# A change to a kernel

A Trainium2 kernel in raw Bass. Each change is traced through the code before it is run; then its result is given, and at the end why.

## The inputs

From the reference program:

~~~python
D_MODEL = 1024
BATCH = 1
SEQ = 512
DEPTH = 1
HEAD_DIM = 64
MIX_WIDTH = D_MODEL
ATTN_WIDTH = MIX_WIDTH // 2
FOURIER_WIDTH = MIX_WIDTH - ATTN_WIDTH
N_FOURIER_GROUPS = FOURIER_WIDTH // HEAD_DIM
N_Q_HEADS = ATTN_WIDTH // HEAD_DIM
Q_PER_KV = 4
N_KV_HEADS = N_Q_HEADS // Q_PER_KV
KV_WIDTH = N_KV_HEADS * HEAD_DIM
IN_PROJ_WIDTH = FOURIER_WIDTH + ATTN_WIDTH + 2 * KV_WIDTH
WINDOW = 128
BLOCK = 128
N_BUCKETS = 32
MAX_DISTANCE = 128
N_EXPERTS = 16
CAPACITY_FACTOR = 2
D_EXPERT = 1024
N_ADA = 6
EPS = 1e-6
DEPTH_2 = 2
BLOCK_Q = 128
NORM_EPS = 1e-6
MLA_HEADS = 8
MLA_Q_RANK = 256
MLA_KV_RANK = 128
MLA_NOPE = 64
MLA_ROPE = 32
MLA_V = 64
ROPE_BASE = 10000.0
DIFF_HEADS = 4
DIFF_QK = 64
DIFF_V = 2 * DIFF_QK
DIL_CONFIGS = ((128, 1), (512, 4), (2048, 16))
DIL_GROUPS = len(DIL_CONFIGS)
DIL_HEADS_PER_GROUP = 4
SB_HEADS = 4
D_FF = 2816
CONV_WIDTH = 3
EVEN_IN = sum(EVEN_SPLITS)
EVEN_OUT = MLA_HEADS * MLA_V + DIFF_HEADS * DIFF_V
SB_QKV = SB_HEADS * HEAD_DIM
def setup_inputs(seed=0):
    out = dict(first_inputs(seed))
    for name, value in second_inputs(seed + 1).items():
        if name != "x":
            out[name + "_2"] = value
    return out
def setup_inputs(seed=0):
    import zlib
    import numpy as np
    out = dict(_drawn_inputs(seed))
    spreads = {}
    factors = {'norm_mix_g': 8.0,
     'norm_ffn_g': 5.161,
     'b_fourier': 2.827,
     'q_norm_g': 8.0,
     'k_norm_g': 8.0,
     'sink': 8.0,
     'ev_cq_g_2': 6.716,
     'ev_ckv_g_2': 3.635,
     'ev_lam_k2_2': 34.176,
     'ffn_conv_b_2': 16.749,
     'ev_lam_q1_2': 8.0,
     'ev_lam_k1_2': 8.0,
     'ev_lam_q2_2': 5.296,
     'ev_subln_g_2': 8.0,
     'ev_post_g_2': 6.221,
     'od_pre_g_2': 5.303,
     'od_post_g_2': 6.708,
     'ffn_pre_g_2': 3.275,
     'ffn_post_g_2': 4.685}
    for name, (base, spread) in spreads.items():
        noise = np.random.default_rng([zlib.crc32(name.encode()), seed]).standard_normal(out[name].shape)
        drawn = base * np.exp(spread * noise) if base else spread * noise
        out[name] = __import__('jax').numpy.asarray(drawn.astype(out[name].dtype))
    for name, factor in factors.items():
        out[name] = (out[name] * factor).astype(out[name].dtype)
    return out
~~~

## The kernel

This version passes the check below. Parts that the changes do not touch are left out, as marked.

~~~python
import math
from contextlib import ExitStack
import numpy as np
import concourse.bass as bass
from concourse import mybir
F32 = mybir.dt.float32
F32R = mybir.dt.float32r
ALU = mybir.AluOpType
ACT = mybir.ActivationFunctionType
AX_X = mybir.AxisListType.X
P = 128
S = 512
TT = S // P
D = 1024
DT = D // P
HD = 64
# ... lines 17 to 26 left out
LAM_INIT = 0.8 - 0.6 * math.exp(-0.3 * 0)
# ... lines 28 to 35 left out
RING = 6
SLAB = 2048
ADA_C = 6 * D // SLAB
VEC_GROUPS = [
# ... lines 40 to 49 left out
    for g, group in enumerate(VEC_GROUPS):
        r = 0
        for name, n, off in group:
# ... lines 53 to 116 left out
def build(nc, t, out, CONST_AT):
    VEC = vec_columns()
    with ExitStack() as ctx:
# ... lines 120 to 122 left out
        def sem(name):
            if name not in sems:
                sems[name] = ctx.enter_context(nc.semaphore(name))
            return sems[name]
        def alias(name, shape, before=0, dtype=F32R):
# ... lines 128 to 135 left out
        xT = sb("xT", [P, DT, S])
# ... lines 137 to 139 left out
        vec = sb("vec", [P, len(VEC_GROUPS) * P])
# ... lines 141 to 158 left out
        bank = [ctx.enter_context(nc.psum_tensor(f"bank{i}", [P, S], F32)) for i in range(8)]
# ... lines 160 to 164 left out
        ident, ones, head_ones = cst("ident"), cst("ones"), cst("head_ones")
        rel, causal = cst("rel"), cst("causal")
        ymix = hT
        def col(name, i=0):
            return vec[:, VEC[name] + i:VEC[name] + i + 1]
        class Area:
            def __init__(self, at=0):
                self.at = at
            def take(self, *shape):
                n = int(np.prod(shape))
# ... lines 175 to 177 left out
                if len(shape) == 1:
                    return v
                names = "abcd"[:len(shape)]
                return v.rearrange(f"p ({' '.join(names)}) -> p {' '.join(names)}",
                                   **{x: s for x, s in zip(names, shape)})
        eps_col = small[:, 0:1]
        silu_0 = vec[:, (len(VEC_GROUPS) - 1) * P + 16:(len(VEC_GROUPS) - 1) * P + 16 + 3 * DT].rearrange("p (k r) -> p k r", r=3)
        qg_col, kg_col = small[:, 1:2], small[:, 2:3]
        neg_lam = small[:, 11:12]
        lam_t = small[:, 12:20]
        sink_b = small[:, 20:28]
        st_max, st_neg, st_den, st_rec = (small[:, 28 + 8 * i:36 + 8 * i].rearrange("p (u r) -> p u r", r=2) for i in range(4))
        subln_g = small[:, 60:61]
# ... lines 191 to 195 left out
        vec_row = a.take(len(VEC_GROUPS), P)
        lam_b = a.take(4, HD)
        lam_p = a.take(2, HD)
        mod_row = a.take(ADA_C, S)
        ADA_BANK = [0, 6]
# ... lines 201 to 281 left out
        u_ff = a.take(2, 2, S)
        assert a.at == LOW_FF
        out_ff = a.take(DT, S)
        slabs = []
# ... lines 286 to 299 stand in the diff
        def slab_view(g):
            n = slot_of(g)
            if n < RING:
                return ring[:, n, :]
            if n in HIGH_SLOTS:
                return moe_high[:, n - HIGH_SLOTS[0], :]
            if n in TAIL_SLOTS:
                at = MOE_TAIL + SLAB * (n - TAIL_SLOTS[0])
# ... lines 308 to 310 left out
        def plan(pieces, used, count):
            g = len(slabs)
            n = slot_of(g)
# ... lines 314 to 316 left out
            before_in_slot[g], slot_holds[n] = slot_holds[n], g
            return g
        shape_of = {}
        def viewed(words, shape):
            g = len(slabs)
            shape_of[g] = (words, shape)
            return shape(slab_view(g)[:, 0:words])
        def plan_cols(w, c0, n, used, count):
            kt = w.shape[0] // P
# ... lines 326 to 328 left out
        def plan_rows(w, k0, nk, used, count):
            n = w.shape[1]
# ... lines 331 to 333 left out
        def loaded(eng, g):
            eng.wait_ge(slot_loaded[slot_of(g)], loaded_at[g])
# ... lines 336 to 339 left out
        def halves(g):
            n = split_slabs.index(g)
            words, shape = shape_of[g]
            return shape(w_high[:, n % 2, 0:words]), shape(ring_low[:, slot_of(g), 0:words])
# ... lines 344 to 348 left out
        def split_act(act, n):
# ... lines 350 to 357 left out
            act.activation(w_high[:, n % 2, 0:words], slab_view(g)[:, 0:words], ACT.Copy).then_inc(sem("split_high"), 1)
        def split_dve(dve, n):
# ... lines 360 to 362 left out
            dve.tensor_tensor(ring_low[:, slot_of(g), 0:words], slab_view(g)[:, 0:words], w_high[:, n % 2, 0:words].bitcast(F32),
                              ALU.subtract).then_inc(sem("split_low"), 1)
        w_ada = t["w_ada"][0]
        ada_w = []
        def plan_ada(c):
            for k in range(DT):
                v = slab_view(len(slabs))
                ada_w.append((plan([(v, w_ada[P * k:P * k + P, SLAB * c:SLAB * c + SLAB])], sem("ada_used"), len(ada_w) + 1), v))
# ... lines 371 to 387 left out
        for j in range(4):
            v = slab_view(len(slabs)).rearrange("p (k n) -> p k n", k=DT)
            cs = slice(256 * j, 256 * j + 256)
# ... lines 391 to 396 left out
        MOE_0 = len(slabs)
# ... lines 398 to 407 left out
            return x[0][2 * pair + e, k0 * 2 * P:(k0 + 1) * 2 * P, :].rearrange("(k p) n -> p k n", p=P)
        GU_BANK = (3, 0)
        SCATTER_BANK = (2, 7)
        LAST_SCATTER_BANK = (4, 5, 6, 7)
# ... lines 412 to 418 stand in the diff
            v = slab_view(len(slabs)).rearrange("p (k n) -> p k n", k=2)
            moe_w.append((plan([(v, moe_source(m // 24, m % 24))], sem("moe_used"), m + 1), v))
        late_slots += sorted(range(RING), key=lambda n: slot_holds[n])
        high_free = [slot_holds[n] - MOE_0 + 1 for n in HIGH_SLOTS]
# ... lines 423 to 458 left out
        class Unit:
            def __init__(self, kind, segs, vals, out, pair, lead=0):
                self.kind, self.segs, self.vals, self.out, self.pair, self.lead = kind, segs, vals, out, pair, lead
                self.width = sum(w for _, w in segs)
                rows = (0,) if kind == "minus" else (0, 1)
                self.chunks = [(r, j, min(4, len(vals) - j)) for r in rows for j in range(0, len(vals), 4)]
# ... lines 465 to 501 left out
        class Attention:
            def __init__(self, units, scale, s, pt, out_banks, ahead, before, copy_own):
# ... lines 504 to 508 left out
                self.seg_end = self.seg0 + sum(len(u.segs) for u in units)
                self.chunk0 = before.chunk_end if before else 0
                self.chunk_end = self.chunk0 + sum(len(u.chunks) for u in units)
                self.late0 = before.late_end if before else 0
                self.late_end = self.late0 + sum(u.kind == "late" for u in units)
                self.bufs = s.shape[1]
            def segs(self, u):
                return self.seg0 + sum(len(x.segs) for x in self.units[:u])
            def turned(self, u):
                return sem("att_turned"), self.chunk0 + sum(len(x.chunks) for x in self.units[:u + 1])
# ... lines 519 to 522 left out
            def out(self, u):
                late = sum(x.kind == "late" for x in self.units[:u + 1])
# ... lines 525 to 527 left out
            def last(self, kind):
                return max(u for u, x in enumerate(self.units) if x.kind == kind)
# ... lines 530 to 533 left out
        def attention_pe(pe, att, after_scores=None):
            units, s = att.units, att.s
            n, u0 = len(units), att.first
            for step in range(n + 1 + att.ahead):
                if step < n:
                    u = step
                    for c, (seg, w) in enumerate(units[u].segs):
# ... lines 541 to 543 left out
                        for r, (q, k, _) in enumerate(seg):
# ... lines 545 to 581 left out
        def attention_act(act, att):
            units, s = att.units, att.s
            n, u0 = len(units), att.first
            def exponents(u):
                act.wait_ge(sem("att_max"), u0 + u + 1)
                w = units[u].lead + units[u].width
                for r in range(2):
                    row = s[:, u % att.bufs, r, 0:w]
                    act.activation(row, row, ACT.Exp, bias=st_neg[:, u % 4, r:r + 1], accum_out=st_den[:, u % 4, r:r + 1])                       .then_inc(sem("att_exp"), 1)
            def turned(u):
                at = att.turned(u - 1)[1] if u else att.chunk0
                for c, (r, j0, m) in enumerate(units[u].chunks):
# ... lines 594 to 596 left out
                    act.activation(att.pt[u % 2][r][:, P * j0:P * (j0 + m)],
                                   bank[TURN_BANKS[(at + c - att.chunk0) % 2]][:, 0:P * m], ACT.Copy).then_inc(sem("att_pt"), 1)
            def out(u):
                o = bank[att.out_banks[u % len(att.out_banks)]]
                act.wait_ge(*att.multiplied(u))
                if units[u].kind == "late":
                    act.activation(spread_rec[:, u % 2, :], o[:, P:2 * P], ACT.Copy).then_inc(sem("att_spread"), 1)
                else:
                    act.activation(units[u].out, o[:, 0:P], ACT.Copy).then_inc(sem("att_out"), 1)
# ... lines 606 to 614 left out
        def attention_dve(dve, mark, att, before_unit=None):
# ... lines 616 to 619 left out
            for step in range(n + 3):
# ... lines 621 to 653 left out
                if 0 <= v < n and units[v].kind != "late":
# ... lines 655 to 657 left out
                    if x.kind == "minus":
# ... lines 659 to 661 left out
                        dve.scalar_tensor_tensor(p0, p1, rec[:, 1:2], p0, ALU.mult, ALU.add).then_inc(sem("att_probs"), 2)
# ... lines 663 to 684 left out
        def wide_step(name, what):
            (at,) = [e for e, steps in WIDE_STEPS.items() if what in steps[name]]
            steps = WIDE_STEPS[at]
            return sem(at), sum(len(steps[n]) for n in WIDE[:WIDE.index(name)]) + steps[name].index(what) + 1
# ... lines 689 to 704 left out
        def rms_root(act, name, norms, n):
            act.wait_ge(sem("norm_summed"), BEFORE[name][0] + sum(len(x[0]) for x in norms[:n + 1]))
# ... lines 707 to 728 left out
        def wide_square(act, name, k, x):
            act.activation(squared(name, k), x, ACT.Square).then_inc(sem("wide_squared"), 1)
        def wide_part(act, name):
            act.wait_ge(*wide_step(name, "second"))
            act.activation(WIDE_PART, bank[SUM_BANK][:, :], ACT.Copy).then_inc(wide_step(name, "part")[0], 1)
# ... lines 734 to 739 left out
        def wide_keep(act, name):
            act.wait_ge(*wide_step(name, "spread"))
            act.activation(root[:, :], bank[SPREAD_BANK][:, :], ACT.Copy).then_inc(wide_step(name, "kept")[0], 1)
        def wide_sum(pe, name, ks):
            pe.wait_ge(sem("wide_squared"), DT * WIDE.index(name) + ks[-1] + 1)
# ... lines 745 to 749 left out
        def token_sums(pe, name, last):
            pe.wait_ge(*wide_step(name, "part"))
# ... lines 752 to 754 left out
            if last:
                pe.wait_ge(sem("wide_squared"), DT * WIDE.index(name) + DT)
# ... lines 757 to 792 left out
        def gain_x_act(act, name, ready, gain, behind=0):
            root_table(act)
            for k in range(DT + behind):
                if k < DT:
                    act.wait_ge(*ready(k))
                    act.activation(h_high[:, k, :], xT[:, k, :], ACT.Copy, scale=gain(k)).then_inc(sem("x_gained"), 1)
# ... lines 799 to 881 left out
        def start_pe(pe, banks, tiles, kts, after=None):
# ... lines 883 to 893 left out
        def tokens(gv, src, i, c0, n):
            g, v = gv
            kt = v.shape[1]
# ... lines 897 to 899 left out
        def split_features(g, low, pick, kt=DT):
            hi, lo = halves(g)
            p = [x for k in range(kt) for x in three(pick(hi, k), pick(lo, k), h_high[:, k, :], low[:, k, :])]
            return (g, [x[0] for x in p], [x[1] for x in p], pick(hi, 0).shape[-1], S)
        def split_columns(gv, low, c0, n=P):
            return split_features(gv[0], low, lambda v, k: v[:, k, c0:c0 + n])
        def split_tokens(gv, low, i, c0, n):
            hi, lo = halves(gv[0])
            t = slice(P * i, P * i + P)
            p = [x for k in range(DT) for x in three(hi[:, k, c0:c0 + n], lo[:, k, c0:c0 + n], h_high[:, k, t], low[:, k, t])]
            return (gv[0], [x[1] for x in p], [x[0] for x in p], P, n)
        def copy_out(eng, name, i, nb, o, m, w, scale=1.0):
            eng.wait_ge(sem(f"{name}_done"), i + 1)
            src = bank[i % nb][0:m, 0:w]
            eng.activation(o, src, ACT.Copy, scale=scale).then_inc(sem(f"{name}_copied"), 1)
# ... lines 915 to 962 left out
        def sb_log_act(act, h):
# ... lines 964 to 970 left out
            act.activation(t, t, ACT.Exp, scale=-1.0).then_inc(sem("sb_small"), 1)
            act.wait_ge(sem("sb_small"), h + 1)
            act.activation(t, t, ACT.Ln, bias=1.0).then_inc(sem("sb_log"), 1)
        def sb_exp_act(act, h):
            act.wait_ge(sem("sb_sum"), h + 1)
            act.activation(sb_a[h % 2], sb_a[h % 2], ACT.Exp).then_inc(sem("sb_exp"), 1)
        def sb_out_act(act, h):
            act.wait_ge(sem("sb_pv"), h + 1)
            act.activation(half(ymix, h)[:, 2 + h // 2, :], bank[4][0:HD, :], ACT.Copy).then_inc(sem("sb_out"), 1)
        def sb_keep_dve(dve, link, h):
# ... lines 981 to 984 left out
            for kt in range(TT):
                o = dve.scalar_tensor_tensor(sb_part(lb, kt), bank[kt][:, 0:S - P * kt], 0.0, sb_part(t, kt), ALU.min, ALU.subtract)
            link(o)
            for kt in range(TT):
                o = dve.tensor_tensor(sb_part(lk, kt), sb_part(lb, kt), bank[kt][:, 0:S - P * kt], ALU.subtract)
            link(o)
# ... lines 991 to 994 left out
        def sb_sum_dve(dve, h):
            if h >= 2:
                dve.wait_ge(sem("sb_pv"), h - 1)
            for kt in reversed(range(TT)):
                dve.wait_ge(sem("sb_after"), TT * h + TT - kt)
                o = dve.tensor_tensor(sb_part(sb_a[h % 2], kt), bank[4 + kt][:, 0:S - P * kt], sb_part(sb_lb[h % 2], kt), ALU.add)
# ... lines 1001 to 1010 left out
        def ff_high_act(act, i, k):
# ... lines 1012 to 1014 left out
            act.activation(ff_half(k)[0], ff[:, k, :], ACT.Copy).then_inc(sem("ff_high"), 1)
        def ff_low_dve(dve, i, k):
            dve.wait_ge(sem("ff_high"), FT * i + k + 1)
            dve.tensor_tensor(ff_half(k)[1], ff[:, k, :], ff_half(k)[0].bitcast(F32), ALU.subtract).then_inc(sem("ff_low"), 1)
        def down_halves(i, half, slab):
            for j in range(FT // 2):
                for k in (2 * j + 2, 2 * j + 3):
                    if k < FT:
                        half(k)
# ... lines 1024 to 1029 stand in the diff
            def load(g):
                pieces, _, _ = slabs[g]
                if before_in_slot[g] is not None:
                    _, used, count = slabs[before_in_slot[g]]
                    sp.wait_ge(used, count)
# ... lines 1035 to 1050 stand in the diff
                load(g)
            for g in range(MOE_0 + MOE_N, len(slabs)):
                load(g)
            for i in range(TT):
                for j in range(2):
                    sp.wait_ge(sem("y_ready"), 2 * i + j + 1)
                    sp.dma_start(out[0][P * i:P * i + P, S * j:S * j + S], x_tok[:, i, S * j:S * j + S]).then_inc(sem("y_stored"), 16)
            sp.wait_ge(sem("y_stored"), 16 * 2 * TT)
        @block.gpsimd
        def _(pool):
            for o, name in ((qg_col, "q_norm_g"), (kg_col, "k_norm_g")):
                for b in range(2):
                    pool.dma_start(o[HD * b:HD * b + HD], t[name].rearrange("a n -> n a")).then_inc(sem("gain_loaded"), 16)
            pool.dma_start(subln_g, t["ev_subln_g_2"].rearrange("a n -> n a")).then_inc(sem("gain_loaded"), 16)
# ... lines 1065 to 1073 stand in the diff
            pool.dma_start(wf[0:HD].rearrange("c (g d) -> c g d", g=8), t["w_fourier"][0].rearrange("g c d -> c g d"))\
                .then_inc(sem("wf_loaded"), 16)
            pool.dma_start(relb[0:N_BUCKETS], t["rel_bias"]).then_inc(sem("relb_loaded"), 16)
            pool.wait_ge(sem("bias_stored"), 16)
# ... lines 1078 to 1080 left out
            pool.wait_ge(sem("four_copied"), TT)
            pool.wait_ge(sem("mask_row"), 1)
            pool.memset(mod_row[:, 1:ADA_C, :], 0.0).then_inc(sem("rest_zero"), 1)
            pool.dma_start(w_rt, t["w_router"][0].rearrange("(k p) e -> p k e", p=P)).then_inc(sem("router_loaded"), 16)
# ... lines 1085 to 1100 stand in the diff
            wide_sum(pe, "mix", range(4))
            wide_sum(pe, "mix", range(4, DT))
            token_sums(pe, "mix", False)
            pe.wait_ge(sem("silu_c"), 1)
            pe.wait_ge(sem("silu_zero"), 1)
            def ada_slab(m):
                loaded(pe, ada_w[m][0])
                c, k = divmod(m, DT)
                row = silu_0[:, k, (1, 1, 0)[c]:(2, 3, 2)[c]]
                for j in range(TT):
                    mm = pe.matmul(bank[ADA_BANK[c > 0]][32 * j:32 * j + row.shape[1], :], row,
                                   ada_w[m][1][:, S * j:S * j + S], start=(m in (0, DT)), stop=(m in (DT - 1, 3 * DT - 1)))
# ... lines 1113 to 1118 stand in the diff
                mm.then_inc(sem("ada_turned"), 1)
            for m in range(DT):
# ... lines 1121 to 1129 stand in the diff
                    pe.matmul(bank[5][0:N_HEADS, :], relb[0:N_BUCKETS + 1, :], cst("bucket")[0:N_BUCKETS + 1, :], start=True,
                              stop=True).then_inc(sem("bias_sum"), 1)
                if QK_AT < i <= QK_AT + len(NORM_QK):
                    rms_sum(pe, "qk", NORM_QK, i - QK_AT - 1)
# ... lines 1134 to 1173 left out
            def turn_x(k):
# ... lines 1175 to 1177 left out
                for i in range(TT):
                    mm = pe.transpose(bank[4 + k % 2][:, P * i:P * i + P], xT[:, k, P * i:P * i + P], ident)
                mm.then_inc(sem("htok_turned"), 1)
            def route(k):
# ... lines 1182 to 1184 left out
                for i in range(TT):
                    mm = pe.matmul(bank[7][:, N_EXP * i:N_EXP * i + N_EXP], xT[:, k, P * i:P * i + P], w_rg[:, k, :],
# ... lines 1187 to 1219 left out
            for i in range(TT):
                mm = pe.transpose(bank[5][0:N_EXP, P * i:P * i + P], aff[:, i, :], ident)
            mm.then_inc(route_step("aff_turned")[0], 1)
            pe.wait_ge(*route_step("rank_ready"))
            for i in range(TT):
                mm = pe.transpose(bank[4][:, N_EXP * i:N_EXP * i + N_EXP], rank[0:N_EXP, P * i:P * i + P],
                                  ident[0:N_EXP, 0:N_EXP])
# ... lines 1227 to 1236 left out
            def turn_x_pe(i, j):
                pe.wait_ge(sem("xrow_copied"), 2 * i + j + 1)
                for k in range(4):
                    mm = pe.transpose(bank[X_BANK[j]][:, P * k:P * k + P], x_rows[:, S * j + P * k:S * j + P * k + P], ident)
                mm.then_inc(sem("x_turned_e"), 1)
            def turn_pick_pe(i):
                pe.wait_ge(sem("scattered"), i * DT)
                pe.wait_ge(sem("hot_ready"), i + 1)
                for tt in range(TT):
                    mm = pe.transpose(bank[6][:, P * tt:P * tt + P], hot[:, tt, :], ident)
# ... lines 1247 to 1369 left out
            def ffn_pe(i):
# ... lines 1371 to 1374 left out
                for n, (g, st, mv, _, _) in enumerate(up_tiles):
# ... lines 1376 to 1384 left out
                for j, (g, _) in enumerate(down):
                    ready_pe(pe, g)
                    hi, lo = halves(g)
                    for k2 in range(2):
# ... lines 1389 to 1391 left out
                        for m in DOWN_ORDER:
# ... lines 1393 to 1395 left out
                            c = slice(P * m, P * m + P)
                            for n, (w, x) in enumerate(three(hi[:, k2, c], lo[:, k2, c], x_hi, x_lo)):
# ... lines 1398 to 1432 left out
            def turn_tokens(src, i, banks):
                for j in range(2):
                    for k in range(4):
                        mm = pe.transpose(bank[banks[j]][:, P * k:P * k + P], src[:, 4 * j + k, P * i:P * i + P], ident)
                return mm
            pe.wait_ge(sem("down_copied"), DT + 5)
            for i in range(2):
                turn_tokens(xT, i, X_TOKEN_BANK[i]).then_inc(sem("x_last_turned"), 1)
            token_sums(pe, "fpost1", True)
            pe.wait_ge(sem("down_copied"), 2 * DT)
            for i in range(TT):
# ... lines 1444 to 1447 left out
                turn_tokens(out_ff, i, OUT_TOKEN_BANK[i % 2]).then_inc(sem("y_turned"), 1)
                if i + 2 < TT:
                    pe.wait_ge(sem("x_last_copied"), 2 * (i + 1))
# ... lines 1451 to 1497 stand in the diff
                    act.dma_start(bias_dram, bias_row[0:N_HEADS]).then_inc(sem("bias_stored"), 16)
                if QK_AT <= i < QK_AT + len(NORM_QK):
                    act.wait_ge(sem("in1_copied"), i + 1)
# ... lines 1501 to 1503 left out
            for h in range(N_HEADS):
                act.wait_ge(sem("bias_flipped"), h + 1)
                act.activation(bias1[:, h, :], bank[4 + h % 2][:, 0:3 * P], ACT.Copy).then_inc(sem("bias_copied"), 1)
            act.wait_ge(sem("chan_zero"), 1)
            act.wait_ge(sem("chan_done"), 1)
            for c in range(2):
                w = bank[4 + c][0:HD, :].rearrange("p (f b d) -> p f b d", b=2, d=HD)
                for b in range(2):
                    act.activation(chan_w[HD * b:HD * b + HD, c, :, HD * b:HD * b + HD], w[:, :, b, :], ACT.Copy)\
                       .then_inc(sem("chan_copied"), 1)
            for i in range(2 * TT):
                f, odd = divmod(i, 2)
                act.wait_ge(sem("dft_done"), i + 1)
                act.activation(seq_dft[:, :, f, odd:HALF + 2:2], bank[i % 4][:, 0:2 * DFT_W].rearrange("p (c n) -> p c n", c=2),
                               ACT.Copy).then_inc(sem("dft_copied"), 1)
# ... lines 1519 to 1526 left out
            def copy_h(k):
                act.wait_ge(sem("htok_turned"), k + 1)
                act.activation(h_tok[:, :, P * k:P * k + P], bank[4 + k % 2][:, :].rearrange("p (i d) -> p i d", i=TT), ACT.Copy)\
                   .then_inc(sem("htok_copied"), 1)
            def square_h(k):
                act.wait_ge(sem("out1_copied"), k + 1)
                wide_square(act, "ffn", k, xT[:, k, :])
# ... lines 1534 to 1536 left out
            act.activation(shift_row, bank[7][:, 0:N_EXP], ACT.Copy).then_inc(route_step("shift_copied")[0], 1)
# ... lines 1538 to 1546 left out
            act.activation(idle_col, eps_col, ACT.Exp)
            copy_h(DT - 1)
            act.wait_ge(*route_step("logit_ready"))
            act.activation(aff, logit, ACT.Exp).then_inc(route_step("aff_exp")[0], 1)
            act.wait_ge(*route_step("aff_turned"))
            act.activation(aff_T[0:N_EXP, :], bank[5][0:N_EXP, :], ACT.Copy).then_inc(route_step("affT_copied")[0], 1)
            def rows_act(i, j):
                act.wait_ge(sem("gathered"), 2 * i + j + 1)
                act.activation(x_rows[:, S * j:S * j + S], bank[GATHER_BANK[j]][:, :], ACT.Copy).then_inc(sem("xrow_copied"), 1)
# ... lines 1556 to 1560 left out
            def pick_act(i):
                act.wait_ge(sem("pick_turned"), i + 1)
                act.activation(pick[:, :], bank[6][:, :], ACT.Copy).then_inc(sem("pick_copied"), 1)
# ... lines 1564 to 1566 left out
            def turned_act(i, e):
                act.wait_ge(sem("act_turned"), i * 2 + (e + 1))
                act.activation(act_T[:, e, :, :].rearrange("p a b -> p (a b)"), bank[5][:, :], ACT.Copy)\
                   .then_inc(sem("actT_copied"), 1)
            def y_act(i, e):
                act.wait_ge(sem("moe_used"), i * (2 * E_SLABS) + 16 + 4 * (e + 1))
                for c in range(2):
                    act.activation(y_high[HD * e:HD * e + HD, S * c:S * c + S], bank[6 + e][HD * c:HD * c + HD, :], ACT.Copy)\
# ... lines 1575 to 1608 left out
            for h in range(MLA_H):
                act.wait_ge(sem("mlaq_done"), h + 1)
                act.activation(q_mla[0:96, h, :], bank[h % 2][0:96, :], ACT.Copy).then_inc(sem("mlaq_copied"), 1)
            for h in range(MLA_H):
                act.wait_ge(sem("mlak_done"), h + 1)
                act.activation(k_mla[0:NOPE, h, :], bank[h % 4][0:NOPE, :], ACT.Copy).then_inc(sem("mlak_copied"), 1)
            for i in range(TT):
                act.wait_ge(sem("mlak_done"), MLA_H + i + 1)
                act.activation(v_mla[:, i, :], bank[(MLA_H + i) % 4][:, :], ACT.Copy).then_inc(sem("mlak_copied"), 1)
# ... lines 1618 to 1625 left out
            def last_x(i):
                act.wait_ge(sem("x_last_turned"), i + 1)
                for j in range(2):
                    act.activation(x_tok[:, i, S * j:S * j + S], bank[X_TOKEN_BANK[i % 2][j]][:, :], ACT.Copy)\
                       .then_inc(sem("x_last_copied"), 1)
            def ffn_act(i):
                gain_x_act(act, f"fpre{i}", lambda k: added(("evpost", "odpost")[i], k + 1),
                           lambda k: col("ffn_pre_g_2", DT * i + k))
                cb, cw = VEC["ffn_conv_b_2"] + 44 * i, VEC["ffn_conv_w_2"] + 132 * i
                for j in range(FT):
                    split_act(act, UP_SPLIT[i] + j + 2)
                    for b in range(2):
# ... lines 1638 to 1642 left out
                        act.activation(conv[:, j % 2, b, :], u_ff[:, j % 2, b, :], ACT.Identity,
                                       scale=vec[:, cw + 88 + f:cw + 89 + f], bias=vec[:, cb + f:cb + f + 1])\
# ... lines 1645 to 1652 left out
                for n, m in enumerate(DOWN_ORDER):
# ... lines 1654 to 1657 left out
                    wide_square(act, f"fpost{i}", n, bank[m][:, :])
# ... lines 1659 to 1684 left out
        def _(dve):
# ... lines 1686 to 1689 left out
                return links[0]
            def link(ins):
                dve.wait_ge(sem("dve_link"), mark(ins))
            dve.memset(eps_col, EPS).then_inc(sem("eps_set"), 1)
# ... lines 1694 to 1709 stand in the diff
                for c in ((0,), (1, 2))[part]:
                    link(dve.tensor_tensor(mod_v[:, c], turned[:, :, :, c - part], b_v[:, c], ALU.add))
            def ada_gain(o, scale, g):
# ... lines 1713 to 1721 stand in the diff
                dve.tensor_tensor(fold[:, 1, k, :], u_tok[:, k, :], u_tok[:, k + 2, :], ALU.subtract).then_inc(sem("folded"), 1)
            for n in range(5):
                x = (q1_tiles + [k1])[n]
                rms_dve(dve, "qk", n, [(x, x, qg_col if n < 4 else kg_col)])
            for f in range(TT):
                dve.wait_ge(sem("four_even"), f + 1)
                b = bank[2 * (f % 2) + 1]
                dve.tensor_tensor(ymix[:, f, 0:HALF + 1], four_a[:, f % 2, 0:HALF + 1], b[:, 0:HALF + 1], ALU.add)
                dve.tensor_tensor(ymix[:, f, S - 1:HALF:-1], four_a[:, f % 2, 1:HALF], b[:, 1:HALF], ALU.subtract)\
# ... lines 1731 to 1736 stand in the diff
                dve.scalar_tensor_tensor(xT[:, k, :], bank[k % 4][:, :], mod[:, 16 + k:17 + k], xT[:, k, :], ALU.mult,
                                         ALU.add).then_inc(sem("out1_copied"), 1)
                if k == 0:
                    ada_gain(gain2, 4 * DT, "norm_ffn_g")
# ... lines 1741 to 1748 left out
            link(dve.tensor_tensor(logit, raw, inverse_col.unsqueeze(2).to_broadcast([P, TT, N_EXP]), ALU.mult))
            link(dve.tensor_tensor(logit, logit, shift_row.unsqueeze(1).to_broadcast([P, TT, N_EXP]), ALU.add))
            link(dve.reduce_max(row_t, logit, AX_X))
            dve.tensor_tensor(logit, logit, row_t.unsqueeze(2).to_broadcast([P, TT, N_EXP]), ALU.subtract)\
               .then_inc(route_step("logit_ready")[0], 1)
            dve.wait_ge(*route_step("aff_exp"))
            link(dve.reduce_sum(row_t, aff, AX_X))
            link(dve.reciprocal(row_t, row_t))
# ... lines 1757 to 1759 left out
            for r in range(CAP // 8):
                link(dve.max(best[0:N_EXP, :], src))
                dst = left[0:N_EXP, r % 2, :]
                link(dve.match_replace(dst, best[0:N_EXP, :], src, -1.0))
                src = dst
            link(dve.tensor_scalar(picked[0:N_EXP, :], src, 0.0, None, ALU.is_lt))
            other = left[0:N_EXP, (CAP // 8) % 2, :]
            link(dve.memset(other, 1.0))
            link(dve.tensor_tensor_scan(rank[0:N_EXP, :], other, picked[0:N_EXP, :], 0.0, ALU.mult, ALU.add))
            link(dve.tensor_tensor(rank[0:N_EXP, :], rank[0:N_EXP, :], picked[0:N_EXP, :], ALU.mult))
            dve.tensor_scalar(rank[0:N_EXP, :], rank[0:N_EXP, :], -1.0, None, ALU.add).then_inc(route_step("rank_ready")[0], 1)
# ... lines 1771 to 1787 left out
            def gain_dve(i):
                dve.wait_ge(sem("gain_summed"), i + 1)
                link(dve.tensor_copy(g_col, bank[5][:, 0:2]))
            def y_dve(i, e):
                for c in range(2):
                    dve.wait_ge(sem("y_high"), 4 * i + 2 * e + c + 1)
                    y = slice(HD * e, HD * e + HD), slice(S * c, S * c + S)
                    dve.tensor_tensor(y_low[y], bank[6 + e][HD * c:HD * c + HD, :], y_high[y].bitcast(F32), ALU.subtract)\
                       .then_inc(sem("y_low"), 1)
            def scattered_dve(i, k, banks):
                dve.wait_ge(sem("scatter_done"), i * DT + (k + 1))
                dve.scalar_tensor_tensor(xT[:, k, :], bank[banks[k % len(banks)]][:, :], mod[:, 40 + k:41 + k], xT[:, k, :],
                                         ALU.mult, ALU.add).then_inc(sem("scattered"), 1)
# ... lines 1801 to 1828 left out
            for i, (o, m, w) in enumerate(evin_out):
# ... lines 1830 to 1840 left out
            R = slice(NOPE, NOPE + ROPE)
            cos, sin = cst("bucket")[R, :], cst("rope_sin")[R, :]
            for h in range(MLA_H):
                dve.wait_ge(sem("mlaq_swapped"), h + 1)
                dve.tensor_tensor(tmp_a[R, :], bank[2 + h % 2][R, :], sin, ALU.mult)
                link(dve.tensor_tensor(tmp_b[R, :], q_mla[R, h, :], cos, ALU.mult))
                dve.tensor_tensor(q_mla[R, h, :], tmp_a[R, :], tmp_b[R, :], ALU.add).then_inc(sem("mlaq_roped"), 1)
# ... lines 1848 to 1850 left out
            link(dve.tensor_tensor(tmp_b[R, :], kr[R, :], cos, ALU.mult))
            link(dve.tensor_tensor(tmp_a[R, :], tmp_a[R, :], tmp_b[R, :], ALU.add))
# ... lines 1853 to 1855 left out
            def diff_bias(u):
                if u >= MLA_UNITS and u % TT == 0:
                    link(dve.scalar_tensor_tensor(dbias, rel, slopes(DIFF_H)[(u - MLA_UNITS) // TT], causal, ALU.mult, ALU.add))
            dve.wait_ge(sem("mlak_copied"), MLA_H + TT)
            attention_dve(dve, mark, EVEN_A, diff_bias)
            for h in range(DIFF_H):
                y = ymix[:, 4 + h, :]
                rms_dve(dve, "sub", h, [(y, y, subln_g)])
# ... lines 1864 to 1866 left out
            def ffn_dve(i):
# ... lines 1868 to 1870 left out
                for j in range(FT):
# ... lines 1872 to 1881 left out
                    for b in range(2):
# ... lines 1883 to 1889 left out
                        dve.scalar_tensor_tensor(y[:, 2:S], u[:, 0:S - 2], vec[:, cw + f:cw + f + 1], y[:, 2:S],
                                                 ALU.mult, ALU.add).then_inc(sem("up_conv"), 1)
# ... lines 1892 to 1896 left out
                for n, m in enumerate(DOWN_ORDER):
                    gain = 1.0 if i == 0 else col("ffn_post_g_2", DT + m)
                    dve.wait_ge(sem("wide_squared"), DT * WIDE.index(f"fpost{i}") + n + 1)
# ... lines 1900 to 1969 left out
~~~

## The check

Each version is built for the chip and then run in the instruction-level simulator with its race detector on. The run must end, and the outputs must be finite and agree with the reference within bounds. A version can fail by a data race, a semaphore race, a deadlock, NaN or inf, wrong values, a read of memory that it has not written, or a refusal by the build. The simulator fills memory that was never written with NaN and refuses most reads of bytes that still belong to an earlier tile. The race detector takes semaphore waits and drains, with what follows from them, as order. Queue order serves between TensorE's matmuls and transposes, except in the row-tile case below; on another engine it does not order a compute instruction's write after an earlier compute instruction's read, whatever the distance. It also counts as data races, when nothing orders them, two engines on one PSUM bank and 32-partition quadrant, reads included; two matmuls from different row tiles of one tiling mode into one bank and quadrant; and two Pool instructions in which different Q7 cores both read or both write the same 16 partitions, the cores being counted from each operand's start partition. A wait on an engine's compute instruction covers its earlier compute instructions. Most reads of SBUF or PSUM bytes last written under another tensor's name are refused, padding included.

## Change 1, to the kernel above

~~~diff
--- before.py
+++ after.py
@@ -286,14 +286,17 @@
         MOE_N = 24 * PAIRS
         HIGH_SLOTS, TAIL_SLOTS, H_SLOTS = (RING, RING + 1), range(RING + 2, RING + 6), (RING + 6, RING + 7)
         N_SLOTS = RING + 8
+        EARLY = 6
         slot_loaded = [sem(f"slot{i}_loaded") for i in range(N_SLOTS)]
         slot_count = [0] * N_SLOTS
         slot_holds = [None] * N_SLOTS
         loaded_at, before_in_slot = {}, {}
         moe_at, moe_slots, late_slots = [], [], []
         def slot_of(g):
+            if g < EARLY:
+                return (*TAIL_SLOTS, *HIGH_SLOTS)[g]
             if not moe_at or g < moe_at[0]:
-                return g % RING
+                return (g - EARLY) % RING
             if g < moe_at[0] + MOE_N:
                 return moe_slots[(g - moe_at[0]) % N_SLOTS]
             return late_slots[(g - moe_at[0] - MOE_N) % RING]
@@ -412,7 +415,7 @@
         GATHER_BANK = (2, 4)
         X_BANK = (2, 1)
         moe_at.append(MOE_0)
-        ring_freed = [(MOE_0 + j) % RING for j in range(RING)]
+        ring_freed = [(MOE_0 - EARLY + j) % RING for j in range(RING)]
         moe_slots += [*HIGH_SLOTS, *TAIL_SLOTS, *ring_freed, *H_SLOTS]
         moe_w = []
         for m in range(MOE_N):
@@ -1024,6 +1027,10 @@
                 n = DOWN_SPLIT[i] + j + 2
                 if n <= (OD_SPLIT if i == 0 else len(split_slabs) - 1):
                     slab(n)
+        def vec_source(name):
+            v = t[name]
+            names = " ".join("abcd"[:len(v.shape)])
+            return v.rearrange(f"{names} -> ({names})").rearrange("(r n) -> r n", n=P)
         @block.sync
         def _(sp):
             sp.dma_start(const[:, 0:FIRST], t["const"][:, 0:FIRST]).then_inc(sem("const_loaded"), 16)
@@ -1035,16 +1042,19 @@
                 for o, i in pieces:
                     sp.dma_start(o, i).then_inc(slot_loaded[slot_of(g)], 16)
             sp.dma_start(x_tok, t["x"][0].rearrange("(i p) d -> p i d", p=P)).then_inc(sem("x_loaded"), 16)
-            for g in range(0):
-                load(g)
-            sp.wait_ge(sem("vec_loaded"), 16 * sum(len(g) for g in VEC_GROUPS))
-            for g in range(0, RING):
+            for g, group in enumerate(VEC_GROUPS):
+                if g:
+                    r = 0
+                    for name, n, off in group:
+                        sp.dma_start(vec_row[r:r + n, g, :], vec_source(name)[off:off + n, :]).then_inc(sem("late_vec_loaded"), 16)
+                        r += n
+            for g in range(0, DT + 2):
                 load(g)
             sp.dma_start(const[:, FIRST:], t["const"][:, FIRST:]).then_inc(sem("tables_loaded"), 16)
-            for g in range(RING, MOE_0):
+            for g in range(DT + 2, MOE_0):
                 load(g)
             for g in range(MOE_0, MOE_0 + MOE_N):
-                if before_in_slot[g] is None and slot_of(g) == TAIL_SLOTS[0]:
+                if g - MOE_0 < N_SLOTS and slot_of(g) == TAIL_SLOTS[0]:
                     sp.wait_ge(*WIN_A.out(len(win_units) - 1))
                 if before_in_slot[g] is None and slot_of(g) == H_SLOTS[0]:
                     sp.wait_ge(sem("out1_done"), DT)
@@ -1065,9 +1075,7 @@
             pool.dma_start(sink_b, t["sink"].to_broadcast([P, N_HEADS])).then_inc(sem("gain_loaded"), 16)
             for i, name in enumerate(("ev_lam_q1_2", "ev_lam_k1_2", "ev_lam_q2_2", "ev_lam_k2_2")):
                 pool.dma_start(lam_b[:, i, :], t[name].to_broadcast([P, HD])).then_inc(sem("lam_loaded"), 16)
-            pool.wait_ge(sem("x_turned"), DT)
-            pool.wait_ge(sem("lam_used"), 1)
-            pool.wait_ge(sem("vec_turned"), len(VEC_GROUPS))
+            pool.wait_ge(sem("ada_used"), len(TAIL_SLOTS))
             pool.memset(chan_w, 0.0).then_inc(sem("chan_zero"), 1)
             pool.wait_ge(sem("chan_zero"), 1)
             pool.memset(relb[N_BUCKETS:N_BUCKETS + 1], 1.0).then_inc(sem("mask_row"), 1)
@@ -1085,16 +1093,16 @@
         @block.tensor
         def _(pe):
             pe.wait_ge(sem("const_loaded"), 16)
-            pe.wait_ge(sem("vec_loaded"), 16 * sum(len(g) for g in VEC_GROUPS))
-            for g, group in enumerate(VEC_GROUPS):
-                n = sum(x[1] for x in group)
-                if g >= 2:
-                    pe.wait_ge(sem("vec_copied"), g - 1)
-                pe.transpose(bank[g % 2][:, 0:n], vec_row[0:n, g, :], ident[0:n, 0:n]).then_inc(sem("vec_turned"), 1)
+            def turn_vec(g):
+                n = sum(x[1] for x in VEC_GROUPS[g])
+                pe.transpose(bank[1 + g][:, 0:n], vec_row[0:n, g, :], ident[0:n, 0:n]).then_inc(sem("vec_turned"), 1)
+            pe.wait_ge(sem("vec_loaded"), 16 * len(VEC_GROUPS[0]))
+            turn_vec(0)
             pe.wait_ge(sem("x_loaded"), 16)
             for k in range(DT):
                 if k >= 4:
                     pe.wait_ge(sem("x_copied"), k - 3)
+                    pe.wait_ge(sem("wide_squared"), k - 3)
                 for i in range(TT):
                     mm = pe.transpose(bank[2 + k % 4][:, P * i:P * i + P], x_tok[:, i, P * k:P * k + P], ident)
                 mm.then_inc(sem("x_turned"), 1)
@@ -1113,6 +1121,7 @@
                 mm.then_inc(sem("ada_used"), 1)
             def ada_turn(part):
                 pe.wait_ge(sem("ada_row"), part + 1)
+                pe.wait_ge(sem("ada_row_dve"), part + 1)
                 for q in range(TT):
                     mm = pe.transpose(bank[ADA_BANK[part]][:, P * q:P * q + 98], mod_row[0:98, part, P * q:P * q + P],
                                       ident[0:98, 0:98])
@@ -1121,9 +1130,14 @@
                 ada_slab(m)
                 if m == 0:
                     wide_spread(pe, "mix")
+                if m == 1:
+                    pe.wait_ge(sem("late_vec_loaded"), 16 * sum(len(g) for g in VEC_GROUPS[1:]))
+                    pe.wait_ge(sem("x_copied"), DT)
+                    for g in range(1, len(VEC_GROUPS)):
+                        turn_vec(g)
             ada_turn(0)
             def in1_after(i):
-                if i == 0:
+                if i == 1:
                     pe.wait_ge(sem("tables_loaded"), 16)
                     pe.wait_ge(sem("relb_loaded"), 16)
                     pe.wait_ge(sem("mask_row"), 1)
@@ -1451,47 +1465,42 @@
                     turn_tokens(xT, i + 2, X_TOKEN_BANK[i]).then_inc(sem("x_last_turned"), 1)
         @block.scalar
         def _(act):
-            flat = {n: t[n] for n in VEC}
-            for g, group in enumerate(VEC_GROUPS):
-                r = 0
-                for name, n, off in group:
-                    v = flat[name]
-                    names = " ".join("abcd"[:len(v.shape)])
-                    v = v.rearrange(f"{names} -> ({names})").rearrange("(r n) -> r n", n=P)
-                    act.dma_start(vec_row[r:r + n, g, :], v[off:off + n, :]).then_inc(sem("vec_loaded"), 16)
-                    r += n
-            for g, group in enumerate(VEC_GROUPS):
-                n = sum(x[1] for x in group)
+            r = 0
+            for name, n, off in VEC_GROUPS[0]:
+                act.dma_start(vec_row[r:r + n, 0, :], vec_source(name)[off:off + n, :]).then_inc(sem("vec_loaded"), 16)
+                r += n
+            def copy_vec(g):
+                n = sum(x[1] for x in VEC_GROUPS[g])
                 act.wait_ge(sem("vec_turned"), g + 1)
-                act.activation(vec[:, P * g:P * g + n], bank[g % 2][:, 0:n], ACT.Copy).then_inc(sem("vec_copied"), 1)
-            act.wait_ge(sem("vec_copied"), len(VEC_GROUPS))
+                act.activation(vec[:, P * g:P * g + n], bank[1 + g][:, 0:n], ACT.Copy).then_inc(sem("vec_copied"), 1)
+            copy_vec(0)
+            act.wait_ge(sem("vec_copied"), 1)
             act.activation(silu_0[:, :, 1], vec[:, VEC["c"]:VEC["c"] + DT], ACT.Silu).then_inc(sem("silu_c"), 1)
             for k in range(DT):
                 act.wait_ge(sem("x_turned"), k + 1)
-                act.activation(xT[:, k, :], bank[2 + k % 4][:, :], ACT.Copy).then_inc(sem("x_copied"), 1)
-            act.wait_ge(sem("lam_dots"), 1)
-            act.activation(lam_t[:, 2:4], lam_t[:, 0:2], ACT.Exp).then_inc(sem("lam_exp"), 1)
+                wide_square(act, "mix", k, bank[2 + k % 4][:, :])
             act.wait_ge(sem("eps_set"), 1)
-            for k in range(DT):
-                act.wait_ge(sem("x_copied"), k + 1)
-                wide_square(act, "mix", k, xT[:, k, :])
             wide_part(act, "mix")
             wide_root(act, "mix")
             def ada_rows(part):
                 act.wait_ge(sem("rest_zero" if part else "rows_zero"), 1)
                 act.wait_ge(sem("ada_used"), 3 * DT if part else DT)
-                for j in range(TT):
+                for j in range(2):
                     rows = slice(32 * j, 32 * j + 1 + part)
                     r = act.activation(mod_row[rows, part, :], bank[ADA_BANK[part]][rows, :], ACT.Copy)
                 r.then_inc(sem("ada_row"), 1)
+            for g in range(1, len(VEC_GROUPS)):
+                copy_vec(g)
             ada_rows(0)
             for k in range(DT):
                 act.wait_ge(*scaled("mix", k + 1))
                 act.activation(hT[:, k, :], hT[:, k, :], ACT.Identity, bias=mod[:, k:k + 1]).then_inc(sem("h1_ready"), 1)
+            act.wait_ge(sem("lam_dots"), 1)
+            act.activation(lam_t[:, 2:4], lam_t[:, 0:2], ACT.Exp).then_inc(sem("lam_exp"), 1)
             act.wait_ge(sem("lam_used"), 1)
             for i, (o, m, w) in enumerate(in1_out):
                 copy_out(act, "in1", i, 4, o, m, w)
-                if i == 0:
+                if i == 1:
                     act.wait_ge(sem("bias_sum"), 1)
                     act.activation(bias_row[0:N_HEADS, :], bank[5][0:N_HEADS, :], ACT.Copy).then_inc(sem("bias_row"), 1)
                     act.wait_ge(sem("bias_row"), 1)
@@ -1694,16 +1703,21 @@
             dve.memset(mod_row[:, 0, :], 0.0).then_inc(sem("rows_zero"), 1)
             dve.memset(silu_0[:, :, 0], 0.0)
             dve.memset(silu_0[:, :, 2], 0.0).then_inc(sem("silu_zero"), 1)
-            dve.wait_ge(sem("lam_loaded"), 64)
-            link(dve.tensor_tensor(lam_p, lam_b[:, 0::2, :], lam_b[:, 1::2, :], ALU.mult))
-            dve.reduce_sum(lam_t[:, 0:2], lam_p, AX_X).then_inc(sem("lam_dots"), 1)
-            dve.wait_ge(sem("lam_exp"), 1)
-            link(dve.tensor_tensor(lam_t[:, 4:5], lam_t[:, 3:4], lam_t[:, 2:3], ALU.subtract))
-            dve.tensor_scalar(neg_lam, lam_t[:, 4:5], -LAM_INIT, None, ALU.add).then_inc(sem("lam_used"), 1)
-            dve.wait_ge(sem("gain_loaded"), 96)
-            link(dve.tensor_scalar(subln_g, subln_g, 1.0 - LAM_INIT, None, ALU.mult))
+            for k in range(DT):
+                dve.wait_ge(sem("x_turned"), k + 1)
+                dve.tensor_copy(xT[:, k, :], bank[2 + k % 4][:, :]).then_inc(sem("x_copied"), 1)
+            dve.wait_ge(sem("x_copied"), DT)
             mod_v = mod[:, :].rearrange("p (c j q) -> p c j q", c=ADA_C, j=TT)
             b_v = vec[:, VEC["b_ada"]:VEC["b_ada"] + 48].rearrange("p (c j q) -> p c j q", c=ADA_C, j=TT)
+            def ada_rows_dve(part):
+                if part:
+                    dve.wait_ge(sem("rest_zero"), 1)
+                dve.wait_ge(sem("rows_zero"), 1)
+                dve.wait_ge(sem("ada_used"), 3 * DT if part else DT)
+                for j in range(2, TT):
+                    rows = slice(32 * j, 32 * j + 1 + part)
+                    r = dve.tensor_copy(mod_row[rows, part, :], bank[ADA_BANK[part]][rows, :])
+                r.then_inc(sem("ada_row_dve"), 1)
             def ada_columns(part):
                 dve.wait_ge(sem("ada_turned"), part + 1)
                 turned = bank[ADA_BANK[part]][:, :].rearrange("p (q j r) -> p j q r", q=TT, j=TT)
@@ -1713,9 +1727,19 @@
                 link(dve.scalar_tensor_tensor(o[:, :], mod[:, scale:scale + DT], 1.0, vec[:, VEC[g]:VEC[g] + DT], ALU.add, ALU.mult))
             wide_inverse(dve, "mix")
             dve.wait_ge(*inverted("mix"))
+            ada_rows_dve(0)
+            dve.wait_ge(sem("vec_copied"), 1)
             ada_columns(0)
             ada_gain(gain1, DT, "norm_mix_g")
             wide_scale(dve, "mix", lambda k: gain1[:, k:k + 1])
+            dve.wait_ge(sem("lam_loaded"), 64)
+            link(dve.tensor_tensor(lam_p, lam_b[:, 0::2, :], lam_b[:, 1::2, :], ALU.mult))
+            dve.reduce_sum(lam_t[:, 0:2], lam_p, AX_X).then_inc(sem("lam_dots"), 1)
+            dve.wait_ge(sem("lam_exp"), 1)
+            link(dve.tensor_tensor(lam_t[:, 4:5], lam_t[:, 3:4], lam_t[:, 2:3], ALU.subtract))
+            dve.tensor_scalar(neg_lam, lam_t[:, 4:5], -LAM_INIT, None, ALU.add).then_inc(sem("lam_used"), 1)
+            dve.wait_ge(sem("gain_loaded"), 96)
+            link(dve.tensor_scalar(subln_g, subln_g, 1.0 - LAM_INIT, None, ALU.mult))
             for k in range(2):
                 dve.wait_ge(sem("in1_copied"), 2 * TT)
                 dve.tensor_tensor(fold[:, 0, k, :], u_tok[:, k, :], u_tok[:, k + 2, :], ALU.add)
@@ -1731,6 +1755,7 @@
                    .then_inc(sem("four_copied"), 1)
             dve.wait_ge(sem("bias_copied"), N_HEADS)
             attention_dve(dve, mark, WIN_A)
+            ada_rows_dve(1)
             ada_columns(1)
             for k in range(DT):
                 dve.wait_ge(sem("out1_done"), k + 1)
~~~

### Trace

1. Hunks in order.
- H1: `EARLY = 6`; slabs 0..3 go to `TAIL_SLOTS` (8..11), 4..5 to `HIGH_SLOTS` (6, 7), later ones to `(g - EARLY) % RING`.
- H2: `ring_freed` shifts by `EARLY`.
- H3: helper `vec_source`.
- H4: SP loads vec groups 1.. on `late_vec_loaded`, drops its `vec_loaded` wait, loads slabs 0..9 before the tables; the `WIN_A.out` condition becomes `g - MOE_0 < N_SLOTS`.
- H5: Pool's three waits before `memset(chan_w)` become `ada_used >= 4`.
- H6: `turn_vec(g)` into `bank[1 + g]`; only group 0 early; the x transposes also wait on `wide_squared >= k - 3`.
- H7: `ada_turn` waits on `ada_row_dve`.
- H8: late `turn_vec` at `m == 1`; bias matmul moves to `i == 1`.
- H9: ScalarE loads group 0 only, squares from `bank[2 + k % 4]`, copies rows j = 0, 1, moves the lam `Exp`; bias copy at `i == 1`.
- H10: VectorE copies `bank[2 + k % 4]` to `xT`; new `ada_rows_dve` for j = 2, 3.
- H11: `ada_rows_dve(0)`, `vec_copied >= 1`, the lam block moved after `wide_scale`.
- H12: `ada_rows_dve(1)`.

2. Slots (H1, H2). g = 0 gives slot 8, g = 3 slot 11, g = 4 slot 6, g = 5 slot 7, g = 6 slot 0, g = 9 slot 3, g = 12 slot 0 again. The next ring slot at `MOE_0` would be `(MOE_0 - 6) % 6`, which is where `ring_freed` starts. With `EARLY` equal to `RING` the residue is unchanged. When MoE reuses slots 6..11, `before_in_slot` is an ada slab, and `load` waits on `ada_used` at its count.

3. SP (H4). The old test `before_in_slot[g] is None` would now be false for slot 8; the new test fires at `g - MOE_0 = 2`, where `moe_slots[2]` is `TAIL_SLOTS[0]`, and only in the first round of 14. The `WIN_A.out` wait is kept. `H_SLOTS` hold nothing early, so their test still fires. Slabs 0..9 have no predecessor, so the tables' DMA is issued without blocking. `late_vec_loaded` is awaited at its full total, so no partial count can meet it. Does the tail or `moe_high` overlap `x_tok`, `vec_row` or `mod_row`? `MOE_TAIL` and the area layout are in lines left out.

4. Pool (H5). Gone: `x_turned >= 8`, `lam_used >= 1`, `vec_turned >= len(VEC_GROUPS)`. `ada_used >= 4` is posted by slab m = 3's last matmul, which on TensorE follows all x transposes and the late `turn_vec` calls at m = 1, so two of the three are recovered. `lam_used` is not: VectorE reads `lam_b` and writes `lam_p` only after `wide_scale`, behind `ada_used >= 8`. Whether `chan_w` overlaps those bytes is decided in lines left out.

5. Producer of the x banks (H6). For k = 0, TensorE writes four transposes `bank[2][:, P * i:P * i + P]`, 128 partitions by 512 columns, and `mm.then_inc(sem("x_turned"), 1)`. Trips: k = 0 bank 2, k = 3 bank 5, k = 4 bank 2 after `x_copied >= 1` and `wide_squared >= 1`, k = 7 bank 5 after both reach 4. "mix" squares post the first counts of `wide_squared`, as `wide_sum(pe, "mix", range(4))` comes first. Both readers are thus finished before a bank is rewritten.

6. The two readers of those banks (H9, H10). ScalarE: `act.wait_ge(sem("x_turned"), k + 1)` then `wide_square(act, "mix", k, bank[2 + k % 4][:, :])`, which is `act.activation(squared(name, k), x, ACT.Square)`. VectorE: `dve.wait_ge(sem("x_turned"), k + 1)` then `dve.tensor_copy(xT[:, k, :], bank[2 + k % 4][:, :])`. Both read the whole bank, all four quadrants. Does any wait place one before the other?
- ScalarE before k = 0 waits on `vec_turned >= 1`, `vec_copied >= 1`, `x_turned >= 1`. The former `act.wait_ge(sem("x_copied"), k + 1)` is removed.
- VectorE before k = 0 issues memsets and waits on `x_turned >= 1` only; it does not wait on `wide_squared` in this loop.
- Through TensorE: `x_turned >= 1` carries const, vec and x loads only. For k = 4, `x_turned >= 5` carries `x_copied >= 1` and `wide_squared >= 1`, which concern trip 0, not trip 4. For k = 7 it carries trip 3.
On every trip the two reads of one bank are released by the same increment and are mutually unordered. The Trainium skill, "PSUM — Partial Sum Buffer", states that two different engines on one bank and quadrant at once collide, a ScalarE read with a VectorE read included. The check counts this pair as a data race, reads included. It stands first at k = 0 on `bank[2]`.

7. Late `turn_vec` (H8). Group 1 writes `bank[2]`, group 2 `bank[3]`, and so on. VectorE's reads are covered by `x_copied >= DT`; ScalarE's squares by `wide_sum(pe, "mix", range(4, DT))`, whose wait reaches `wide_squared >= 8`. `bank[1]` for group 0 is read by `copy_vec(0)` after `vec_turned >= 1`. `SUM_BANK`, `SPREAD_BANK` and the group count are left out, so a clash with them cannot be tested.

8. Split `ada_rows` (H7, H9, H10). ScalarE reads `bank[0]` partitions 0 and 32, quadrants 0 and 1; VectorE reads 64 and 96, quadrants 2 and 3. These are disjoint, so no bank conflict arises. `mod_row` writes follow `rows_zero` on both engines, and `ada_turn` waits on both `ada_row` and `ada_row_dve` before overwriting the bank. For part 1, VectorE waits on `rest_zero` and `ada_used >= 24` after `WIN_A`; where `ada_turn(1)` stands is left out. A PSUM source and an SBUF destination are legal for `tensor_copy`.

9. `vec` readers (H11). VectorE waits on `vec_copied >= 1` only, yet `ada_turned >= 1` follows `ada_row`, posted by ScalarE after all `copy_vec(g)`; a wait on a compute instruction covers that engine's earlier compute instructions, so every group is in place before `b_v` is read. `silu_c` reads `VEC["c"]` after group 0 alone; the group list is left out.

10. Lam and bias moves. ScalarE waits on `lam_dots` after its `h1_ready` loop; VectorE posts it after `wide_scale`, then waits on `lam_exp`, then posts `lam_used`: a chain without a cycle. The bias matmul and its copy both move to `i == 1`, tied by `bias_sum`.

11. Weighing. Step 6 is an unordered pair on every schedule, in printed lines, and comes at the first x tile, before the open items of steps 4 and 7. No printed operand calls for a refusal by the build. The run is expected to stop on a PSUM bank conflict between ScalarE's `Square` and VectorE's `tensor_copy` on `bank[2]`.

Verdict before the run: it fails with a data race (chance of passing: 4 in 100).

### Result

The version failed with a data race.

~~~text
PsumBankConflict: PSUM bank conflict (core 0): Activation READ(bank2) and the earlier DVE READ(bank2) both use PSUM bank 2, partitions 0-31, and nothing orders them: the earlier instruction is DVE instruction #5 and engine Activation is only synchronized with DVE instructions through #0.
Prior Instruction I-11879 : DVE TensorCopy wait:S[x_turned]>=1 out=[dt.float32@xT_set:[[4096, 128], [1, 512]]] in=[dt.float32@bank2_set:[[512, 128], [1, 512]]]  update:S[x_copied]++1
Current Instruction I-9753 : ACT Activation wait:S[x_turned]>=1 out=[dt.float32@hT_set:[[4096, 128], [1, 512]]] in=[dt.float32@bank2_set:[[512, 128], [1, 512]], 0, 1, 0] func=ActivationFunctionType.Square  update:S[wide_squared]++1
~~~

## Trying a fix

Step 6 found this: DVE instruction #5, I-11879, and Activation I-9753 both start on `x_turned` >= 1 and read `bank2`. A repair can order each pair; ScalarE waiting on `x_copied` >= k + 1 suffices, because that count already implies the transposes.

~~~diff
--- before.py
+++ after.py
@@ -1478,5 +1478,5 @@
             act.activation(silu_0[:, :, 1], vec[:, VEC["c"]:VEC["c"] + DT], ACT.Silu).then_inc(sem("silu_c"), 1)
             for k in range(DT):
-                act.wait_ge(sem("x_turned"), k + 1)
+                act.wait_ge(sem("x_copied"), k + 1)
                 wide_square(act, "mix", k, bank[2 + k % 4][:, :])
             act.wait_ge(sem("eps_set"), 1)
~~~

Each square now follows the copy of the same bank. The next copy there, four trips later, follows `wide_squared` >= k - 3 through `x_turned`, so both directions are ordered. VectorE's loop waits on no square, so no cycle arises. The risk is a second fault in left-out lines: the overlap of `chan_w` with the lam area, early slabs over other data, a clash with `SUM_BANK` or `SPREAD_BANK`, or the place of `ada_turn(1)`. A pass is somewhat likelier than not. Chance of passing: 68 in 100.

The patched version passed the check.

The run confirms that ordering each square after the copy of its bank is enough for the check; no chip ran the patched version. The patch cures the fault with the order that the pair needs, and keeps the squares reading PSUM. It gives up the overlap of a bank's copy and square. Squaring from `xT` is another possible mend. The forecast's risks were guesses at left-out lines. From trip 4 on VectorE's loop does wait on a square, through `x_turned`; it is the square of four trips earlier, so there is still no cycle.

## Why change 1 failed

The rule is that two engines may not use one bank and quadrant unordered, reads included. The check states it, and the Trainium skill, "PSUM — Partial Sum Buffer", agrees. Before the change ScalarE alone read these banks in the x loop; it copied them to `xT` and squared from there.

Results on a chip could be harmed too (not run): the same page reports error status 1004 and mostly wrong data for colliding readers when their accesses overlap in time.

The trace in hindsight. Step 6 decided it, and it holds. Steps 3, 4, 7, 8 and 9 rested partly on left-out lines: the tail and `moe_high` layout, `chan_w` against `lam_b` and `lam_p`, `SUM_BANK` and `SPREAD_BANK`, the place of `ada_turn(1)`, and the group that holds `VEC["c"]`. The patched version keeps all of those lines unchanged, so the doubts are settled for the simulator's check. Step 7's cover of ScalarE's bank reads by `wide_squared >= 8` still holds there, as ScalarE still squares from the banks.

To carry over. When a change gives a PSUM bank a second reader on another engine, check that waits order the two reads, directly or through a third engine, or that they use different quadrants, or that one reads the SBUF copy; waiting on the same producer increment does not by itself order two readers, and unordered reads of one bank and quadrant are a conflict.
